# A change to a kernel

A Trainium2 kernel in raw Bass. Each change is traced through the code before it is run; then its result is given, and at the end why.

## The inputs

From the reference program:

~~~python
D_MODEL = 1024
BATCH = 1
SEQ = 1024
DEPTH = 1
ROPE_THETA = 10000.0
EPS = 1e-6
Q_BLOCK = 128
MLA_HEADS = 4
MLA_Q_RANK = 256
MLA_KV_RANK = 256
MLA_NOPE_DIM = 128
MLA_ROPE_DIM = 64
MLA_V_DIM = 128
DIFF_HEADS = 4
DIFF_QK_DIM = 64
DIFF_V_DIM = 2 * DIFF_QK_DIM
MIX_WIDTH = MLA_HEADS * MLA_V_DIM + DIFF_HEADS * DIFF_V_DIM
IN_SPLITS = (MLA_Q_RANK, MLA_KV_RANK, MLA_ROPE_DIM,
             DIFF_HEADS * 2 * DIFF_QK_DIM, DIFF_HEADS * 2 * DIFF_QK_DIM, DIFF_HEADS * DIFF_V_DIM)
IN_COLS = sum(IN_SPLITS)
N_GROUPS = 4
EXPERTS_PER_GROUP = 8
N_EXPERTS = N_GROUPS * EXPERTS_PER_GROUP
TOP_K = 2
D_EXPERT = 512
MOE_BLOCK = 128
CHUNK = 64
N_MIXERS = 2
CONV_WIDTH = 3
N_HEADS = 16
HEAD_DIM = D_MODEL // N_HEADS
LEFT_CHUNKS = 8
BAND = (LEFT_CHUNKS + 1) * CHUNK
MAX_REL_DIST = 256
N_REL = 2 * MAX_REL_DIST + 1
D_FF = (((8 * D_MODEL + 2) // 3 + 255) // 256) * 256
N_CONV_LAYERS = (DEPTH + N_MIXERS - 1) // N_MIXERS
N_ATTN_LAYERS = DEPTH // N_MIXERS
N_ADA = 6
def setup_inputs(seed=0):
    out = dict(first_inputs(seed))
    for name, value in second_inputs(seed + 1).items():
        if name != "x":
            out[name + "_2"] = value
    return out
def setup_inputs(seed=0):
    import zlib
    import numpy as np
    out = dict(_drawn_inputs(seed))
    spreads = {}
    factors = {'norm1_g': 8.0,
     'q_a_norm_g': 8.0,
     'w_q_up': 2.856,
     'kv_a_norm_g': 8.0,
     'lambda_q1': 8.0,
     'lambda_k1': 2.744,
     'lambda_q2': 200.0,
     'lambda_k2': 2.971,
     'subln_g': 8.0,
     'norm2_g': 4.373,
     'b_router_group': 8.0,
     'b_router_expert': 8.0,
     'norm_gains_2': 3.707}
    for name, (base, spread) in spreads.items():
        noise = np.random.default_rng([zlib.crc32(name.encode()), seed]).standard_normal(out[name].shape)
        drawn = base * np.exp(spread * noise) if base else spread * noise
        out[name] = __import__('jax').numpy.asarray(drawn.astype(out[name].dtype))
    for name, factor in factors.items():
        out[name] = (out[name] * factor).astype(out[name].dtype)
    return out
~~~

## The kernel

This version passes the check below. Parts that the changes do not touch are left out, as marked.

~~~python
from contextlib import ExitStack
import numpy as np
import concourse.bass as bass
from concourse import mybir
ALU = mybir.AluOpType
ACT = mybir.ActivationFunctionType
F32 = mybir.dt.float32
F32R = mybir.dt.float32r
U32 = mybir.dt.uint32
AX_X = mybir.AxisListType.X
ds = bass.ds
P = 128
T = 1024
D = 1024
NT = T // P
KD = D // P
HALF = 512
EPS = 1e-6
QR, KVR, NOPE, ROPE, VD = 256, 256, 128, 64, 128
HEADS = 4
DQK = 64
QH = NOPE + ROPE
# ... lines 23 to 26 left out
GROUPS, PER_GROUP = 4, 8
EXPERTS = GROUPS * PER_GROUP
FE = 512
# ... lines 30 to 32 left out
MAX_BLOCKS = 48
# ... lines 34 to 39 left out
def sems(nc, g, names):
    made = [nc.alloc_semaphore(n) for n in names.split()]
    g.sems += made
    return made
# ... lines 44 to 46 left out
    g.sems = []
def load_constants(nc, g, a):
# ... lines 49 to 52 left out
    with ExitStack() as ctx:
        const_in, rows_in, lam_in, rows_clear, turned, vec_ready, prod, lam_sum, lam_exp, ones_ready = sems(nc, g, "const_in rows_in lam_in rows_clear turned vec_ready prod lam_sum lam_exp ones_ready")
# ... lines 55 to 60 left out
        g.col = {}
        n_rows = 0
        with nc.Block() as block:
# ... lines 64 to 90 left out
            def _(dve):
# ... lines 92 to 101 left out
                dve.scalar_tensor_tensor(out=g.neg_lam[:], in0=lame[:, 1:2], scalar=-LAMBDA_INIT,
                                         in1=lame[:, 0:1], op0=ALU.add, op1=ALU.subtract).then_inc(lam_sum, 1)
                dve.wait_ge(turned, 2)
                dve.tensor_copy(g.vcol[:], pv[:]).then_inc(vec_ready, 1)
def sum_columns(pe, out, acc, ones):
    for j in range(KD):
        o = pe.matmul(out[:, j:j + 1], acc[:, j * P:(j + 1) * P], ones[:, 0:1], start=True, stop=True)
    return o
def sum_rows(pe, out, acc, ones):
    for h in range(2):
# ... lines 112 to 125 stand in the diff
            @block.sync
# ... lines 127 to 141 stand in the diff
            def _(dve):
                dve.wait_ge(c_ready, 1)
                for s in range(2):
                    for k in range(KD):
                        if k % (KD // 2) == 0:
                            dve.wait_ge(sec_in[2 * s + k // (KD // 2)], 16)
                        if k == 0:
                            dve.tensor_scalar(acc[:, s, :], sec[:, s, k, :], g.cond[:, 0, 0:1], None, ALU.mult).then_inc(part, 1)
                        else:
                            dve.wait_ge(part, KD * s + k)
# ... lines 152 to 163 left out
def partial_modulation(nc, g, block, ctx, tag, w, b, cond, first, count, at):
    part_in0, part_in1, bias_in, part, scaled, seen, biased, acc_out = sems(
        nc, g, " ".join(tag + s for s in "part_in0 part_in1 bias_in part scaled seen biased acc_out".split()))
    part_in = (part_in0, part_in1)
    rows = ctx.enter_context(nc.sbuf_tensor(tag + "mrows", [P, 2, D], F32))
    acc = ctx.enter_context(nc.sbuf_tensor(tag + "macc", [P, 2, D], F32))
    bias = ctx.enter_context(nc.sbuf_tensor(tag + "mbias", [1, D], F32))
    w_v = w[0].rearrange("(p k) n -> p k n", k=KD)
    @block.gpsimd
    def _(pool):
        def load(i, k):
            pool.dma_start(rows[:, k % 2, :], w_v[:, k, ds((i + first) * D, D)]).then_inc(part_in[k % 2], 16)
        def section(i, first_one=False, last=False):
# ... lines 177 to 197 left out
            pool.dma_start(g.acc_dram[ds(i + at, 1)].squeeze(0), acc[:, 1, :]).then_inc(acc_out, 16)
# ... lines 199 to 201 left out
        with pool.Fori(1, count - 1) as i:
            section(i)
        section(count - 1, last=True)
        pool.wait_ge(acc_out, 16 * count)
def three_passes(pe, out, stat, mov, start, stop):
# ... lines 207 to 218 stand in the diff
        rows = ctx.enter_context(nc.sbuf_tensor(tag + "rows", [P, 2, D], F32)) if keep is not None else None
        full = ctx.enter_context(nc.sbuf_tensor(tag + "full", [P, 2, T], F32)) if split is not None else None
        pt = ctx.enter_context(nc.psum_tensor(tag + "pt", [P, 2, T], F32))
# ... lines 222 to 234 stand in the diff
                with act.Fori(0, KD // 2) as i:
                    for b in range(2):
                        act.wait_ge(turned, 2 * i + b + 3)
                        if split is not None:
                            act.wait_ge(low, 2 * i + b + 1)
                        to = full[:, b:b + 1, :] if split is not None else out_t[:, ds(2 * i + b, 1), :]
                        act.activation(to, pt[:, b:b + 1, :], ACT.Identity,
                                       bias=g.b_col[:, ds(2 * i + b, 1)], scale=g.a_col[:, ds(2 * i + b, 1)]).then_inc(turned_free, 1)
            @block.vector
            def _(dve):
                dve.scalar_tensor_tensor(out=g.a_col[:], in0=mod[:, 8:16], scalar=1.0, in1=gain, op0=ALU.add, op1=ALU.mult)
# ... lines 246 to 299 left out
def rope_rotate(dve, out, ps, g, tmp, rows, step, k0):
    dve.tensor_tensor(tmp[0:rows, 0, :], ps[0:rows, :], g.cs[0:rows, 0, :], ALU.mult)
    for q in range(rows // 32):
        o = dve.tensor_tensor(tmp[32 * q:32 * q + 32, 1, :], ps[32 * (q ^ 1):32 * (q ^ 1) + 32, :],
                              g.cs[32 * q:32 * q + 32, 1, :], ALU.mult)
    o.then_inc(step, 1)
    dve.wait_ge(step, k0 + 1)
    return dve.tensor_tensor(out, tmp[0:rows, 0, :], tmp[0:rows, 1, :], ALU.add)
def latents(nc, g, a, w, w_in, ahead):
    with ExitStack() as ctx:
        proj, raw, squared, ssq, rooted, recip_r, lat_done, ps_free, rope_step = sems(nc, g, "l_proj l_raw l_squared l_ssq l_rooted l_recip l_done l_ps_free l_rope")
        raws = ctx.enter_context(nc.sbuf_tensor("l_raw", [P, 4, T], F32))
        sqs = g.dmix
        root = ctx.enter_context(nc.sbuf_tensor("l_root", [P, 2, T], F32))
        rinv = ctx.enter_context(nc.sbuf_tensor("l_rinv", [P, 2, T], F32))
        tmp = ctx.enter_context(nc.sbuf_tensor("l_tmp", [P, 2, T], F32))
        ps = ctx.enter_context(nc.psum_tensor("l_ps", [P, 2, T], F32))
        pss = ctx.enter_context(nc.psum_tensor("l_pss", [P, 2, T], F32))
        with nc.Block() as block:
            @block.sync
            def _(sp):
                ahead(sp)
# ... lines 322 to 327 stand in the diff
                        pe.wait_ge(ps_free, c - 1)
                    for h in range(2):
# ... lines 330 to 343 stand in the diff
                    act.wait_ge(proj, c + 1)
                    act.activation(raws[:, c, :], ps[:, c % 2, :], ACT.Copy).then_inc(raw, 1)
# ... lines 346 to 358 stand in the diff
                    dve.wait_ge(recip_r, j + 1)
# ... lines 360 to 365 stand in the diff
        for j, c0 in enumerate((DQ0, DK0, DV0)):
            sp.dma_start(w[:, :, j * P:(j + 1) * P], win[:, :, ds(c0 + h * P, P)]).then_inc(w_in, 16)
    else:
        wq = a["w_q_up"][0].rearrange("(k p) n -> p k n", p=P)
        wkv = a["w_kv_up"][0].rearrange("(k p) n -> p k n", p=P)
        sp.dma_start(w[:, :, 0:QH], wq[:, :, ds(h * QH, QH)]).then_inc(w_in, 16)
        sp.dma_start(w[:, :, QH:], wkv[:, :, ds(h * KVH, KVH)]).then_inc(w_in, 16)
def attention(nc, g, a, tag, diff, w, w_in, beside, ahead=None):
    maps = 2 if diff else 1
    scale = float(DQK if diff else QH) ** -0.5
    kin = KD if diff else QR // P
    uses = (2 + NT, 1 + NT) if diff else (2 + NT // 2, 2 + NT // 2)
    n_proj = 3 if diff else 4
    with ExitStack() as ctx:
# ... lines 380 to 384 left out
        def sb(name, shape):
            return ctx.enter_context(nc.sbuf_tensor(tag + name, shape, F32))
# ... lines 387 to 392 left out
        tmp = pr if diff else e[:, :, 0, :]
# ... lines 394 to 400 left out
        ps = [ctx.enter_context(nc.psum_tensor(tag + f"ps{i}", [P, T], F32)) for i in range(2)]
# ... lines 402 to 406 left out
        with nc.Block() as block:
# ... lines 408 to 418 left out
            def _(pe):
# ... lines 420 to 423 left out
                with pe.Fori(0, HEADS) as h:
# ... lines 425 to 466 left out
                    def turn(i):
                        pe.wait_ge(probs, NT * h + i + 1)
                        pe.wait_ge(t_free, NT * h + i + 1)
                        src = pr[:, i % 2, :] if diff else e[:, i % 2, 0, :]
# ... lines 471 to 489 left out
            def _(act):
# ... lines 491 to 496 left out
                with act.Fori(0, HEADS) as h:
# ... lines 498 to 524 left out
                    for i in range(NT):
                        for m in range(maps):
# ... lines 527 to 530 left out
                            act.activation(e[:, i % 2, m, :], ps[buf][:], ACT.Exp, bias=nm[:, i % 2, m:m + 1], scale=scale,
                                           accum_out=sm[:, i % 2, m:m + 1]).then_inc(expd, 1)
# ... lines 533 to 602 left out
def head_norm(nc, g, mix_b):
# ... lines 604 to 606 left out
    with ExitStack() as ctx:
        acc_in0, acc_in1, acc_in2, acc_in3, sec_ps, sec_out, squared, summed, rooted, inv, done, high, low = sems(
# ... lines 609 to 611 left out
        sq = ctx.enter_context(nc.sbuf_tensor("hn_sq", [P, 2, T], F32))
        root = ctx.enter_context(nc.sbuf_tensor("hn_root", [P, 2, T], F32))
        gs = ctx.enter_context(nc.sbuf_tensor("hn_gs", [P, 1], F32))
        ps = ctx.enter_context(nc.psum_tensor("hn_ps", [P, 2, T], F32))
        pm = ctx.enter_context(nc.psum_tensor("hn_pm", [P, 2, D], F32))
        with nc.Block() as block:
# ... lines 618 to 650 left out
            def _(pe):
                def section(i):
# ... lines 653 to 655 left out
                    add = sum_rows if sections[i][1] else sum_columns
# ... lines 657 to 670 left out
            def _(dve):
                dve.tensor_scalar(gs[:], g.col["sub_g"], 1.0 - LAMBDA_INIT, None, ALU.mult).then_inc(inv, 1)
                for h in range(HEADS):
                    dve.wait_ge(rooted, h + 1)
                    dve.reciprocal(root[:, h % 2, :], root[:, h % 2, :]).then_inc(inv, 1)
                    dve.wait_ge(inv, h + 2)
                    dve.scalar_tensor_tensor(out=g.dmix[:, h, :], in0=g.dmix[:, h, :], scalar=gs[:], in1=root[:, h % 2, :],
                                             op0=ALU.mult, op1=ALU.mult).then_inc(done, 1)
# ... lines 679 to 690 stand in the diff
        junk = ctx.enter_context(nc.sbuf_tensor(tag + "junk", [P, D], F32)) if gain is not None else None
# ... lines 692 to 701 stand in the diff
                for k in range(KD):
                    if k >= 2:
                        sp.wait_ge(low, k - 1)
# ... lines 705 to 722 stand in the diff
                    for k in range(KD):
                        if r == 0:
                            pe.wait_ge(low, k + 1)
                        for m in range(4):
                            n = 4 * r + m
                            if r == 1 and k == 0:
                                pe.wait_ge(scaled, m + 1)
                            for h in range(2):
                                cols = slice(h * HALF, (h + 1) * HALF)
                                o = three_passes(pe, ps[:, m, cols], [x[:, n * P:(n + 1) * P] for x in src(k)],
                                                 [x[:, k, cols] for x in w], k == 0, k == KD - 1)
                            if k == KD - 1:
                                o.then_inc(done, 1)
            @block.scalar
            def _(act):
                for k in range(KD):
                    act.wait_ge(raw_in[k % 2], 16 * (k // 2 + 1))
                    act.activation(w[0][:, k, :], raw[:, k % 2, :], ACT.Copy).then_inc(high, 1)
                def square_x(n):
# ... lines 742 to 748 stand in the diff
                        if n:
                            act.wait_ge(squared, n)
                        act.activation(junk[:], ps[:, n % 4, :], ACT.Square, accum_out=ss[:, 0, n:n + 1]).then_inc(squared, 1)
                        act.wait_ge(squared, n + 1)
                        act.activation(ss[:, 1, n:n + 1], ss[:, 0, n:n + 1], ACT.Sqrt, bias=g.eps[:], scale=1.0 / D).then_inc(rooted, 1)
# ... lines 754 to 757 left out
            def _(dve):
# ... lines 759 to 762 left out
                if gain is not None:
                    dve.wait_ge(gain_in, 16)
                    dve.tensor_tensor(gr[:], gr[:], gate, ALU.mult).then_inc(gg, 1)
                    dve.wait_ge(gg, 1)
                    row = gr[:]
                for n in range(NT):
                    if gain is None:
                        dve.wait_ge(done, n + 1)
                        dve.tensor_tensor(t[:, n % 2, :], ps[:, n % 4, :], row, ALU.mult).then_inc(scaled, 1)
                    else:
                        dve.wait_ge(rooted, n + 1)
                        dve.reciprocal(ss[:, 2, n:n + 1], ss[:, 1, n:n + 1]).then_inc(inv, 1)
                        dve.wait_ge(inv, n + 1)
# ... lines 776 to 783 stand in the diff
    wr, br, iota = sb("wr", [P, KD, GROUPS + EXPERTS]), sb("br", [P, GROUPS + EXPERTS]), sb("iota", [P, MAX_BLOCKS])
    tri, tok = sb("tri", [P, P]), sb("tok", [P, NT])
    def load(sp):
        sp.dma_start(wr[:, :, 0:GROUPS], a["w_router_group"][0].rearrange("(k p) n -> p k n", p=P)).then_inc(w_in, 16)
        sp.dma_start(wr[:, :, GROUPS:], a["w_router_expert"][0].rearrange("(k p) n -> p k n", p=P)).then_inc(w_in, 16)
        sp.dma_start(br[:, 0:GROUPS], a["b_router_group"][0].partition_broadcast(P)).then_inc(b_in, 16)
        sp.dma_start(br[:, GROUPS:], a["b_router_expert"][0].partition_broadcast(P)).then_inc(b_in, 16)
        sp.dma_start(iota[:], a["const_iota"][0].partition_broadcast(P)).then_inc(c_in, 16)
        sp.dma_start(tri[:], a["const_before"]).then_inc(c_in, 16)
        sp.dma_start(tok[:], a["const_token"]).then_inc(c_in, 16)
# ... lines 794 to 800 stand in the diff
        wr, br, iota, tri, tok = consts
        lg = sb("lg", [P, NT, NL])
        gl = sb("gl", [P, NT, 8])
        gm = sb("gm", [P, NT, 8])
# ... lines 805 to 820 left out
        one = sb("one", [P, EXPERTS])
        sel = sb("sel", [P, NT, EXPERTS])
        dst = sb("dst", [P, 2, NT])
        cmp = sb("cmp", [1, MAX_BLOCKS, EXPERTS])
# ... lines 825 to 830 stand in the diff
        prt = ctx.enter_context(nc.psum_tensor("r_prt", [P, MAX_BLOCKS], F32))
        NE = NT * EXPERTS
        with nc.Block() as block:
            @block.sync
            def _(sp):
                sp.wait_ge(pads, 1)
                sp.dma_start(g.row_token.rearrange("(p n) a -> p (n a)", p=P), zero[:]).then_inc(zeroed, 16)
                sp.wait_ge(scattered, 16 * 2 * NT)
                sp.dma_start(rt[:], g.row_token.rearrange("(n p) a -> n (p a)", p=P)).then_inc(table_in, 16)
                sp.wait_ge(table_in, 16)
# ... lines 841 to 849 stand in the diff
                bv = both[:].rearrange("p n e -> p (n e)")
                pe.matmul(pp[:, 0:NE], tri[:], bv, start=True, stop=True).then_inc(prefix, 1)
                pe.matmul(pn[:, 0:NE], g.ones[:], bv, start=True, stop=True).then_inc(prefix, 1)
                pe.wait_ge(table_in, 16)
# ... lines 854 to 859 stand in the diff
            @block.vector
            def _(dve):
                count = [0]
                def seq(o):
                    count[0] += 1
                    o.then_inc(step, 1)
                    dve.wait_ge(step, count[0])
                def bc(x, n):
                    return x.unsqueeze(2).broadcast_to([P, NT, n])
                dve.memset(zero[:], 0.0).then_inc(pads, 1)
# ... lines 870 to 950 left out
def experts(nc, g, a):
    with ExitStack() as ctx:
# ... lines 953 to 957 left out
        def sb(name, shape, dt=F32):
            return ctx.enter_context(nc.sbuf_tensor("e_" + name, shape, dt))
# ... lines 960 to 965 left out
        sg = sb("sg", [P, 2, FE])
# ... lines 967 to 972 left out
        py = ctx.enter_context(nc.psum_tensor("e_py", [P, D], F32))
# ... lines 974 to 979 left out
        with nc.Block() as block:
            @block.sync
            def _(sp):
                def expert(j):
                    return sp.value_load(g.blocks[0:1, ds(j, 1)], min_val=0, max_val=EXPERTS - 1)
                def load_gu(j, b):
                    ex = expert(j)
# ... lines 987 to 989 left out
                def load_d(j, b):
                    ex = expert(j)
# ... lines 992 to 1099 left out
            def _(act):
                def silu(j, b):
# ... lines 1102 to 1128 left out
def combine(nc, g, a):
    with ExitStack() as ctx:
        x_in, x_out, fg_in, rows_in0, rows_in1, rows_in2, rows_in3, first, added, squared, rooted, inv, normed, x_sq = sems(
# ... lines 1132 to 1135 left out
        junk = ctx.enter_context(nc.sbuf_tensor("c_junk", [P, 2, D], F32))
        ss = ctx.enter_context(nc.sbuf_tensor("c_ss", [P, 3, NT], F32))
# ... lines 1138 to 1191 left out
def short_conv(nc, g, a, h_t, y_t):
    with ExitStack() as ctx:
        asked, raw_in0, raw_in1, raw_in2, high, low, used, c_out, u_done, t1, t2, t3, freed, y_high, y_low, halo = sems(
            nc, g, "s_asked s_raw_in0 s_raw_in1 s_raw_in2 s_high s_low s_used s_c_out s_u_done s_t1 s_t2 s_t3 s_freed s_y_high s_y_low s_halo")
        raw_in = (raw_in0, raw_in1, raw_in2)
        raw = ctx.enter_context(nc.sbuf_tensor("s_raw", [P, 3, KD, P], F32))
# ... lines 1198 to 1201 left out
        ps = [ctx.enter_context(nc.psum_tensor(f"s_ps{i}", [P, 1, T], F32)) for i in range(3)]
# ... lines 1203 to 1205 left out
        with nc.Block() as block:
# ... lines 1207 to 1251 left out
            def _(dve):
# ... lines 1253 to 1260 left out
                def chunk(f, last):
# ... lines 1262 to 1282 left out
                    dve.tensor_copy(y_t[0][:, ds(f, 1), :], t[:, 1:2, :]).then_inc(y_high, 1)
                    dve.wait_ge(y_high, f + 1)
                    dve.tensor_tensor(y_t[1][:, ds(f, 1), :], t[:, 1:2, :], y_t[0][:, ds(f, 1), :].bitcast(F32), ALU.subtract).then_inc(y_low, 1)
# ... lines 1286 to 1288 left out
                with dve.Fori(0, KD - 1) as f:
                    chunk(f, False)
                chunk(KD - 1, True)
def feed_forward(nc, g, a, out):
    NH = NT // 2
# ... lines 1294 to 1307 stand in the diff
        w = [sb(f"w{j}", [P, 2, D], F32R) for j in range(2)]
        sg = sb("sg", [P, 2, TH])
        y = sb("y", [P, 2, TH])
        r = sb("r", [P, 2, D])
        gr = sb("gr", [P, D])
        ss = sb("ss", [P, 6, NH])
        ps = ctx.enter_context(nc.psum_tensor("f_ps", [P, NH, 2, HALF], F32))
# ... lines 1315 to 1330 stand in the diff
                            sp.dma_start(raw[:, s, :].rearrange("p (k n) -> p k n", k=KD), w_up[:, :, s, ds(f * P, P)]).then_inc(raw_in[s], 16)
                    with sp.Fori(0, KF // 2) as f:
                        for s in range(2):
                            sp.wait_ge(low, PIECES * h + 2 * KF + 2 * f + s + 1)
# ... lines 1335 to 1342 stand in the diff
                pe.sem_inc(turned, 2)
                with pe.Fori(0, 2) as h:
                    pe.wait_ge(scaled, NH * h + 1)
                    for k in range(KD):
                        pe.wait_ge(staged, KD * h + k + 1)
                        pe.wait_ge(full_done, KD * h + k + 1)
                        for n in range(NH):
                            o = pe.transpose(ps[:, 0, k % 2, n * P:(n + 1) * P], sg[:, k % 2, n * P:(n + 1) * P], g.ident[:])
                        o.then_inc(turned, 1)
                    with pe.Fori(0, KF) as f:
                        pe.wait_ge(h_low, KD * h + KD)
# ... lines 1354 to 1375 left out
            def _(act):
# ... lines 1377 to 1382 left out
                with act.Fori(0, 2) as h:
# ... lines 1384 to 1387 left out
                    for k in range(KD):
# ... lines 1389 to 1391 left out
                        act.activation(y[:, k % 2, :], ps[:, 0, k % 2, :], ACT.Identity, bias=g.b_col[:, k:k + 1],
                                       scale=g.a_col[:, k:k + 1]).then_inc(full_done, 1)
# ... lines 1394 to 1410 left out
            def _(dve):
                dve.sem_inc(low, 2)
                dve.sem_inc(acted, 1)
                dve.sem_inc(scaled, 1)
                dve.scalar_tensor_tensor(out=g.a_col[:], in0=g.mod2[:, 1, 8:16], scalar=1.0, in1=g.col["g2"], op0=ALU.add, op1=ALU.mult)
                dve.tensor_copy(g.b_col[:], g.mod2[:, 1, 0:8]).then_inc(ab, 1)
                dve.wait_ge(gain_in, 16)
                dve.tensor_tensor(gr[:], gr[:], g.gate2[:, 1, :], ALU.mult).then_inc(gg, 1)
                dve.wait_ge(gg, 1)
                def rest(j_in_half, h, s):
                    dve.wait_ge(high, PIECES * h + j_in_half + 1)
                    dve.tensor_tensor(w[1][:, s, :], raw[:, s, :], w[0][:, s, :].bitcast(F32), ALU.subtract).then_inc(low, 1)
# ... lines 1423 to 1436 stand in the diff
                            dve.tensor_copy(h_t[0][:, k - 1, :], y[:, (k - 1) % 2, :]).then_inc(h_high, 1)
                            dve.wait_ge(h_high, KD * h + k)
                            dve.tensor_tensor(h_t[1][:, k - 1, :], y[:, (k - 1) % 2, :], h_t[0][:, k - 1, :].bitcast(F32),
                                              ALU.subtract).then_inc(h_low, 1)
                    with dve.Fori(0, KF) as f:
                        rest(2 * f + 2, h, 0)
                        dve.wait_ge(h_low, KD * h + KD)
                        dve.wait_ge(silu, KF * h + f + 2)
                        dve.wait_ge(used, PIECES * h + 2 * f + 4)
                        dve.tensor_tensor(y[:, 0, :], sg[:, 0, :], pu, ALU.mult).then_inc(acted, 1)
                        dve.wait_ge(acted, KF * h + f + 2)
                        rest(2 * f + 3, h, 1)
                        dve.tensor_copy(a_t[0][:, ds(f, 1), :], y[:, 0:1, :]).then_inc(a_high, 1)
                        dve.wait_ge(a_high, KF * h + f + 1)
                        dve.tensor_tensor(a_t[1][:, ds(f, 1), :], y[:, 0:1, :], a_t[0][:, ds(f, 1), :].bitcast(F32),
# ... lines 1452 to 1455 left out
                    for n in range(NH):
                        dve.wait_ge(rooted, NH * h + n + 1)
                        dve.reciprocal(ss[:, 5, n:n + 1], ss[:, 4, n:n + 1]).then_inc(inv2, 1)
                        dve.wait_ge(inv2, NH * h + n + 1)
# ... lines 1460 to 1466 stand in the diff
    with ExitStack() as ctx:
        g.sems = []
        def sb(name, shape, dt=F32):
            return ctx.enter_context(nc.sbuf_tensor(name, shape, dt))
        g.ident = sb("ident", [P, P])
        g.ones = sb("ones", [P, P])
        g.eps = sb("eps", [P, 1])
# ... lines 1474 to 1476 left out
        g.mod = sb("mod", [P, 2, 16])
        g.mod2 = sb("mod2", [P, 2, 16])
        g.ss = sb("ss", [P, NT])
# ... lines 1480 to 1488 left out
        g.x_dram = nc.dram_tensor("x_rows", [T, D], F32, kind="Internal").ap()
# ... lines 1490 to 1492 left out
            return [where.enter_context(nc.sbuf_tensor(f"{name}{j}", [P, chunks, T], F32R)) for j in range(2)]
        with ExitStack() as first:
            g.gate = first.enter_context(nc.sbuf_tensor("gate", [P, 2, D], F32))
            with ExitStack() as mixed:
# ... lines 1497 to 1512 stand in the diff
                    with ExitStack() as mla:
                        g.lat = mla.enter_context(nc.sbuf_tensor("lat", [P, 4, T], F32))
                        g.kpe = mla.enter_context(nc.sbuf_tensor("kpe", [ROPE, T], F32))
                        w_mla = mla.enter_context(nc.sbuf_tensor("w_mla", [P, QR // P, QH + KVH], F32))
                        with lat_w:
                            latents(nc, g, a, w_lat, lat_in, lambda sp: load_head(sp, a, w_mla, mla_in, False, 0))
                        attention(nc, g, a, "am_", False, w_mla, mla_in, (a["w_ada"], a["b_ada"], g.cond[:, 0, :], 2, 4, 0),
                                  ahead=lambda sp: load_head(sp, a, w_diff, diff_in, True, 0))
                    attention(nc, g, a, "ad_", True, w_diff, diff_in, (a["ada_w_2"], a["ada_b_2"], g.cond[:, 1, :], 0, 6, 4))
                    mix_b = pair(mixed, "mix_b", HEADS)
                    head_norm(nc, g, mix_b)
                    clear_sems(nc, g)
# ... lines 1525 to 1531 stand in the diff
                consts, load_router = router_constants(nc, x1, a, *router_in)
                norm_transposed(nc, g, "n2_", g.col["norm2_g"], g.mod[:, 1, :], out_t=g.ht, keep=g.xn_dram, ahead=load_router)
                route(nc, g, consts, *router_in)
            clear_sems(nc, g)
            experts(nc, g, a)
            hidden = ExitStack()
            h_t = [hidden.enter_context(nc.sbuf_tensor(f"h2_{j}", [P, KD, T], F32R, side="right")) for j in range(2)]
            with nc.sbuf_tensor("x2_rows", [P, NT, D], F32) as g.x:
                combine(nc, g, a)
                norm_transposed(nc, g, "n3_", g.col["g0"], g.mod2[:, 0, :], split=h_t)
        with ExitStack() as conv:
# ... lines 1543 to 1552 stand in the diff
    ang = inv.astype(np.float32)[:, None] * np.arange(T, dtype=np.float32)[None, :]
    cos, sin = np.cos(ang).astype(np.float32), np.sin(ang).astype(np.float32)
    rope = np.zeros((2, P, T), np.float32)
    for q in range(P // half):
        rope[0, q * half:(q + 1) * half] = cos
        rope[1, q * half:(q + 1) * half] = sin if q % 2 else -sin
    return {
        "const_rope": rope,
        "const_ident": np.eye(P, dtype=np.float32),
        "const_before": np.triu(np.ones((P, P), np.float32), 1),
# ... lines 1563 to 1586 left out
~~~

## The check

Each version is built for the chip and then run in the instruction-level simulator with its race detector on. The run must end, and the outputs must be finite and agree with the reference within bounds. A version can fail by a data race, a semaphore race, a deadlock, NaN or inf, wrong values, a read of memory that it has not written, or a refusal by the build. The simulator fills memory that was never written with NaN and refuses most reads of bytes that still belong to an earlier tile. The race detector takes semaphore waits and drains, with what follows from them, as order. Queue order serves between TensorE's matmuls and transposes, except in the row-tile case below; on another engine it does not order a compute instruction's write after an earlier compute instruction's read, whatever the distance. It also counts as data races, when nothing orders them, two engines on one PSUM bank and 32-partition quadrant, reads included; two matmuls from different row tiles of one tiling mode into one bank and quadrant; and two Pool instructions in which different Q7 cores both read or both write the same 16 partitions, the cores being counted from each operand's start partition. A wait on an engine's compute instruction covers its earlier compute instructions. Most reads of SBUF or PSUM bytes last written under another tensor's name are refused, padding included.

## Change 1, to the kernel above

~~~diff
--- before.py
+++ after.py
@@ -112,14 +112,15 @@
         cols = slice(h * HALF, (h + 1) * HALF)
         o = pe.matmul(out[:, cols], ones[:], acc[:, cols], start=True, stop=True)
     return o
-def first_modulation(nc, g, a, ahead):
+def first_modulation(nc, g, a):
     with ExitStack() as ctx:
-        c_in, bias_in, c_ready, sec_in0, sec_in1, sec_in2, sec_in3, part, summed, col_ps, col_out = sems(
-            nc, g, "m_c_in m_bias_in m_c_ready m_sec_in0 m_sec_in1 m_sec_in2 m_sec_in3 m_part m_summed m_col_ps m_col_out")
+        x_in, sq, c_in, bias_in, c_ready, sec_in0, sec_in1, sec_in2, sec_in3, part, summed, col_ps, col_out = sems(
+            nc, g, "m_x_in m_sq m_c_in m_bias_in m_c_ready m_sec_in0 m_sec_in1 m_sec_in2 m_sec_in3 m_part m_summed m_col_ps m_col_out")
         sec_in = (sec_in0, sec_in1, sec_in2, sec_in3)
         ct = ctx.enter_context(nc.sbuf_tensor("m_ct", [P, 2, KD], F32))
         sec = ctx.enter_context(nc.sbuf_tensor("m_sec", [P, 2, KD, D], F32))
         bias, acc = g.dmix[0:1, 0:2, :], g.dmix[:, 2:4, :]
+        junk = ctx.enter_context(nc.sbuf_tensor("m_junk", [P, D], F32))
         pcol = ctx.enter_context(nc.psum_tensor("m_pcol", [P, 2 * KD], F32))
         w_v = a["w_ada"][0].rearrange("(p k) n -> p k n", k=KD)
         with nc.Block() as block:
@@ -127,15 +128,20 @@
             def _(sp):
                 for i, c in enumerate((a["c"], a["c_2"])):
                     sp.dma_start(ct[:, i, :], c[0].rearrange("(p k) -> p k", k=KD)).then_inc(c_in, 16)
+                sp.dma_start(g.x[:], a["x"][0].rearrange("(n p) d -> p n d", p=P)).then_inc(x_in, 16)
                 for q in range(4):
                     s, k = q // 2, q % 2 * (KD // 2)
                     sp.dma_start(sec[:, s, k:k + KD // 2, :], w_v[:, k:k + KD // 2, s * D:(s + 1) * D]).then_inc(sec_in[q], 16)
                 sp.dma_start(bias, a["b_ada"][0:1, 0:2 * D].rearrange("a (s n) -> a s n", s=2)).then_inc(bias_in, 16)
-                ahead(sp)
             @block.scalar
             def _(act):
                 act.wait_ge(c_in, 32)
                 act.activation(g.cond[:], ct[:], ACT.Silu).then_inc(c_ready, 1)
+                act.wait_ge(x_in, 16)
+                for n in range(NT):
+                    if n:
+                        act.wait_ge(sq, n)
+                    act.activation(junk[:], g.x[:, n, :], ACT.Square, accum_out=g.ss[:, n:n + 1]).then_inc(sq, 1)
                 act.wait_ge(col_ps, 1)
                 act.activation(g.mod[:, 0, :], pcol[:], ACT.Copy).then_inc(col_out, 1)
             @block.vector
@@ -207,12 +213,11 @@
     for n, (i, j) in enumerate(((0, 0), (1, 0), (0, 1))):
         o = pe.matmul(out, stat[i], mov[j], start=start and n == 0, stop=stop and n == 2)
     return o
-def norm_transposed(nc, g, tag, gain, mod, out_t=None, split=None, keep=None, x_in=None, ahead=None):
+def norm_transposed(nc, g, tag, gain, mod, out_t=None, split=None, keep=None, ahead=None):
     with ExitStack() as ctx:
-        sq, root, rstd_ready, ab, staged, turned, turned_free, row_ready, row_out0, row_out1, high, low = sems(
-            nc, g, " ".join(tag + s for s in "sq root rstd_ready ab staged turned turned_free row_ready row_out0 row_out1 high low".split()))
+        root, rstd_ready, ab, staged, turned, turned_free, row_ready, row_out0, row_out1, high, low = sems(
+            nc, g, " ".join(tag + s for s in "root rstd_ready ab staged turned turned_free row_ready row_out0 row_out1 high low".split()))
         row_out = (row_out0, row_out1)
-        junk = ctx.enter_context(nc.sbuf_tensor(tag + "junk", [P, D], F32))
         rs = ctx.enter_context(nc.sbuf_tensor(tag + "rs", [P, NT], F32))
         rstd = ctx.enter_context(nc.sbuf_tensor(tag + "rstd", [P, NT], F32))
         stage = ctx.enter_context(nc.sbuf_tensor(tag + "stage", [P, 2, NT, P], F32))
@@ -222,13 +227,6 @@
         with nc.Block() as block:
             @block.scalar
             def _(act):
-                if x_in is not None:
-                    act.wait_ge(x_in, 16)
-                    for n in range(NT):
-                        if n:
-                            act.wait_ge(sq, n)
-                        act.activation(junk[:], g.x[:, n, :], ACT.Square, accum_out=g.ss[:, n:n + 1]).then_inc(sq, 1)
-                    act.wait_ge(sq, NT)
                 act.activation(rs[:], g.ss[:], ACT.Sqrt, bias=g.eps[:], scale=1.0 / D).then_inc(root, 1)
                 act.wait_ge(ab, 1)
                 act.sem_inc(turned_free, 2)
@@ -322,6 +320,13 @@
             @block.tensor
             def _(pe):
                 pe.wait_ge(w_in, 16)
+                def sum_squares(j):
+                    pe.wait_ge(squared, 2 * j + 2)
+                    for h in range(2):
+                        for c in range(2):
+                            o = pe.matmul(pss[:, j, h * HALF:(h + 1) * HALF], g.ones[:], sqs[:, 2 * j + c, h * HALF:(h + 1) * HALF],
+                                          start=(c == 0), stop=(c == 1))
+                    o.then_inc(ssq, 1)
                 for c in range(5):
                     m = P if c < 4 else ROPE
                     if c >= 2:
@@ -330,14 +335,9 @@
                         for k in range(KD):
                             o = pe.matmul(ps[0:m, c % 2, h * HALF:(h + 1) * HALF], w[:, k, c * P:c * P + m],
                                           g.ht[:, k, h * HALF:(h + 1) * HALF], start=(k == 0), stop=(k == KD - 1))
+                        if h == 0 and c % 2 == 0 and c >= 2:
+                            sum_squares(c // 2 - 1)
                     o.then_inc(proj, 1)
-                for j in range(2):
-                    pe.wait_ge(squared, 2 * j + 2)
-                    for h in range(2):
-                        for c in range(2):
-                            o = pe.matmul(pss[:, j, h * HALF:(h + 1) * HALF], g.ones[:], sqs[:, 2 * j + c, h * HALF:(h + 1) * HALF],
-                                          start=(c == 0), stop=(c == 1))
-                    o.then_inc(ssq, 1)
             @block.scalar
             def _(act):
                 for c in range(4):
@@ -346,13 +346,13 @@
                     act.wait_ge(raw, c + 1)
                     act.sem_inc(ps_free, 1)
                     act.activation(sqs[:, c, :], raws[:, c, :], ACT.Square).then_inc(squared, 1)
-                for j in range(2):
-                    act.wait_ge(ssq, j + 1)
-                    act.activation(root[:, j, :], pss[:, j, :], ACT.Sqrt, bias=g.eps[:], scale=1.0 / QR).then_inc(rooted, 1)
+                    if c == 2:
+                        act.wait_ge(ssq, 1)
+                        act.activation(root[:, 0, :], pss[:, 0, :], ACT.Sqrt, bias=g.eps[:], scale=1.0 / QR).then_inc(rooted, 1)
+                act.wait_ge(ssq, 2)
+                act.activation(root[:, 1, :], pss[:, 1, :], ACT.Sqrt, bias=g.eps[:], scale=1.0 / QR).then_inc(rooted, 1)
             @block.vector
             def _(dve):
-                dve.wait_ge(proj, 5)
-                rope_rotate(dve, g.kpe[:], ps[:, 0, :], g, tmp, ROPE, rope_step, 0).then_inc(lat_done, 1)
                 for j, gain in enumerate(("q_g", "kv_g")):
                     dve.wait_ge(rooted, j + 1)
                     dve.reciprocal(rinv[:, j, :], root[:, j, :]).then_inc(recip_r, 1)
@@ -360,6 +360,8 @@
                     for c in range(2):
                         dve.scalar_tensor_tensor(out=g.lat[:, 2 * j + c, :], in0=raws[:, 2 * j + c, :], scalar=g.col[gain][:, c:c + 1],
                                                  in1=rinv[:, j, :], op0=ALU.mult, op1=ALU.mult).then_inc(lat_done, 1)
+                dve.wait_ge(proj, 5)
+                rope_rotate(dve, g.kpe[:], ps[:, 0, :], g, tmp, ROPE, rope_step, 0).then_inc(lat_done, 1)
 def load_head(sp, a, w, w_in, diff, h):
     if diff:
         win = a["w_in"][0].rearrange("(k p) n -> p k n", p=P)
@@ -679,12 +681,12 @@
                 for h in range(HEADS):
                     dve.wait_ge(high, h + 1)
                     dve.tensor_tensor(mix_b[1][:, h, :], g.dmix[:, h, :], mix_b[0][:, h, :].bitcast(F32), ALU.subtract).then_inc(low, 1)
-def project_rows(nc, g, tag, src, w_dram, gate, x_from, x_to, x_keep=None, gain=None):
+def project_rows(nc, g, tag, src, w_dram, gate, x_from, x_keep, x_to=None, gain=None):
     with ExitStack() as ctx:
-        raw_in0, raw_in1, x_in0, x_in1, x_out0, x_out1, gain_in, gg, high, low, done, squared, rooted, inv, scaled, added, x_sq = sems(
-            nc, g, " ".join(tag + s for s in ("raw_in0 raw_in1 x_in0 x_in1 x_out0 x_out1 gain_in gg high low done squared rooted inv "
+        raw_in0, raw_in1, x_in, x_out, gain_in, gg, high, low, done, squared, rooted, inv, scaled, added, x_sq = sems(
+            nc, g, " ".join(tag + s for s in ("raw_in0 raw_in1 x_in x_out gain_in gg high low done squared rooted inv "
                                               "scaled added x_sq").split()))
-        raw_in, x_in, x_out = (raw_in0, raw_in1), (x_in0, x_in1), (x_out0, x_out1)
+        raw_in = (raw_in0, raw_in1)
         raw = ctx.enter_context(nc.sbuf_tensor(tag + "raw", [P, 2, D], F32))
         w = [ctx.enter_context(nc.sbuf_tensor(tag + f"w{j}", [P, KD, D], F32R)) for j in range(2)]
         gr = ctx.enter_context(nc.sbuf_tensor(tag + "gr", [P, D], F32)) if gain is not None else None
@@ -692,10 +694,7 @@
         x2 = ctx.enter_context(nc.sbuf_tensor(tag + "x2", [P, D], F32))
         ss = ctx.enter_context(nc.sbuf_tensor(tag + "ss", [P, 3, NT], F32))
         t = ctx.enter_context(nc.sbuf_tensor(tag + "t", [P, 2, D], F32))
-        xr = None if x_keep is not None else ctx.enter_context(nc.sbuf_tensor(tag + "xr", [P, 2, D], F32))
         ps = ctx.enter_context(nc.psum_tensor(tag + "ps", [P, 4, D], F32))
-        def x_tile(n):
-            return x_keep[:, n, :] if x_keep is not None else xr[:, n % 2, :]
         with nc.Block() as block:
             @block.sync
             def _(sp):
@@ -705,18 +704,12 @@
                     sp.dma_start(raw[:, k % 2, :], w_dram[k * P:(k + 1) * P, :]).then_inc(raw_in[k % 2], 16)
                 if gain is not None:
                     sp.dma_start(gr[:], gain.partition_broadcast(P)).then_inc(gain_in, 16)
-                for n in range(NT):
-                    if n >= 2:
-                        sp.wait_ge(x_out[n % 2], 16 * (n // 2))
-                        sp.wait_ge(x_sq, n - 1)
-                    sp.dma_start(x_tile(n), x_from[n * P:(n + 1) * P, :]).then_inc(x_in[n % 2], 16)
-                    if n >= 1:
-                        sp.wait_ge(added, n)
-                        sp.dma_start(x_to[(n - 1) * P:n * P, :], x_tile(n - 1)).then_inc(x_out[(n - 1) % 2], 16)
-                sp.wait_ge(added, NT)
-                sp.dma_start(x_to[(NT - 1) * P:, :], x_tile(NT - 1)).then_inc(x_out[(NT - 1) % 2], 16)
-                for b in range(2):
-                    sp.wait_ge(x_out[b], 8 * NT)
+                sp.dma_start(x_keep[:], x_from.rearrange("(n p) d -> p n d", p=P)).then_inc(x_in, 16)
+                if x_to is not None:
+                    for n in range(NT):
+                        sp.wait_ge(added, n + 1)
+                        sp.dma_start(x_to[n * P:(n + 1) * P, :], x_keep[:, n, :]).then_inc(x_out, 16)
+                    sp.wait_ge(x_out, 16 * NT)
             @block.tensor
             def _(pe):
                 for r in range(2):
@@ -742,7 +735,7 @@
                     act.wait_ge(added, n + 1)
                     if n:
                         act.wait_ge(x_sq, n)
-                    act.activation(x2[:], x_tile(n), ACT.Square, accum_out=g.ss[:, n:n + 1]).then_inc(x_sq, 1)
+                    act.activation(x2[:], x_keep[:, n, :], ACT.Square, accum_out=g.ss[:, n:n + 1]).then_inc(x_sq, 1)
                 for n in range(NT):
                     if gain is not None:
                         act.wait_ge(done, n + 1)
@@ -776,8 +769,8 @@
                         dve.scalar_tensor_tensor(out=t[:, n % 2, :], in0=ps[:, n % 4, :], scalar=ss[:, 2, n:n + 1], in1=row,
                                                  op0=ALU.mult, op1=ALU.mult).then_inc(scaled, 1)
                     dve.wait_ge(scaled, n + 1)
-                    dve.wait_ge(x_in[n % 2], 16 * (n // 2 + 1))
-                    dve.tensor_tensor(x_tile(n), x_tile(n), t[:, n % 2, :], ALU.add).then_inc(added, 1)
+                    dve.wait_ge(x_in, 16)
+                    dve.tensor_tensor(x_keep[:, n, :], x_keep[:, n, :], t[:, n % 2, :], ALU.add).then_inc(added, 1)
 def router_constants(nc, where, a, w_in, b_in, c_in):
     def sb(name, shape):
         return where.enter_context(nc.sbuf_tensor("r_" + name, shape, F32))
@@ -794,7 +787,7 @@
     return (wr, br, iota, tri, tok), load
 def route(nc, g, consts, w_in, b_in, c_in):
     with ExitStack() as ctx:
-        logit, pads, step, ex, prefix, scattered, zeroed, table_in, table_t, done = sems(nc, g, "r_logit r_pads r_step r_ex r_prefix r_scattered r_zeroed r_table_in r_table_t r_done")
+        logit_t, logit_row, logit, pads, step, ex, prefix, scattered, zeroed, table_in, table_t, done = sems(nc, g, "r_logit_t r_logit_row r_logit r_pads r_step r_ex r_prefix r_scattered r_zeroed r_table_in r_table_t r_done")
         def sb(name, shape, dt=F32):
             return ctx.enter_context(nc.sbuf_tensor("r_" + name, shape, dt))
         NL = GROUPS + EXPERTS
@@ -825,6 +818,8 @@
         blk = sb("blk", [1, MAX_BLOCKS + 1])
         zero = sb("zero", [P, MAX_BLOCKS])
         rt = sb("rt", [MAX_BLOCKS, P])
+        lt = sb("lt", [NL, T])
+        plt = ctx.enter_context(nc.psum_tensor("r_plt", [NL, 2, HALF], F32))
         pl = ctx.enter_context(nc.psum_tensor("r_pl", [P, NT, 64], F32))
         pp = ctx.enter_context(nc.psum_tensor("r_pp", [P, HALF], F32))
         pn = ctx.enter_context(nc.psum_tensor("r_pn", [P, HALF], F32))
@@ -841,9 +836,13 @@
             @block.tensor
             def _(pe):
                 pe.wait_ge(w_in, 32)
+                for hf in range(2):
+                    for k in range(KD):
+                        o = pe.matmul(plt[:, hf, :], wr[:, k, :], g.ht[:, k, hf * HALF:(hf + 1) * HALF], start=(k == 0), stop=(k == KD - 1))
+                    o.then_inc(logit_t, 1)
+                pe.wait_ge(logit_row, 2)
                 for n in range(NT):
-                    for k in range(KD):
-                        o = pe.matmul(pl[:, n, 0:NL], g.ht[:, k, n * P:(n + 1) * P], wr[:, k, :], start=(k == 0), stop=(k == KD - 1))
+                    o = pe.transpose(pl[:, n, 0:NL], lt[:, n * P:(n + 1) * P], g.ident[0:NL, 0:NL])
                 o.then_inc(logit, 1)
                 pe.wait_ge(ex, 2)
                 pe.wait_ge(c_in, 48)
@@ -854,6 +853,9 @@
                 pe.transpose(prt[:], rt[:], g.ident[0:MAX_BLOCKS, 0:MAX_BLOCKS]).then_inc(table_t, 1)
             @block.scalar
             def _(act):
+                for hf in range(2):
+                    act.wait_ge(logit_t, hf + 1)
+                    act.activation(lt[:, hf * HALF:(hf + 1) * HALF], plt[:, hf, :], ACT.Copy).then_inc(logit_row, 1)
                 act.wait_ge(ex, 1)
                 act.activation(gd[:], gd[:], ACT.Exp).then_inc(done, 1)
                 act.activation(dl[:], dl[:], ACT.Exp).then_inc(done, 1)
@@ -1294,14 +1296,14 @@
     TH = T // 2
     PIECES = 3 * KF
     with ExitStack() as ctx:
-        names = ("raw_in0 raw_in1 high low used x_in x_out gain_in gg root inv staged turned full_done h_high h_low silu acted a_high "
+        names = ("raw_in0 raw_in1 high low used x_out gain_in gg root inv staged turned full_done h_high h_low silu acted a_high "
                  "a_low down squared rooted inv2 scaled added ab")
-        (raw_in0, raw_in1, high, low, used, x_in, x_out, gain_in, gg, root, inv, staged, turned, full_done, h_high, h_low, silu, acted,
+        (raw_in0, raw_in1, high, low, used, x_out, gain_in, gg, root, inv, staged, turned, full_done, h_high, h_low, silu, acted,
          a_high, a_low, down, squared, rooted, inv2, scaled, added, ab) = sems(nc, g, " ".join("f_" + s for s in names.split()))
         raw_in = (raw_in0, raw_in1)
         def sb(name, shape, dt=F32):
             return ctx.enter_context(nc.sbuf_tensor("f_" + name, shape, dt))
-        x = sb("x", [P, NH, D])
+        x = g.x
         h_t = [sb(f"h{j}", [P, KD, TH], F32R) for j in range(2)]
         a_t = [sb(f"a{j}", [P, KF, TH], F32R) for j in range(2)]
         raw = sb("raw", [P, 2, D])
@@ -1315,16 +1317,12 @@
         pg, pu = ps[:, 0, 0, :], ps[:, 0, 1, :]
         w_up = a["ffn_w_gate_up_2"][0].rearrange("(k p) (s n) -> p k s n", p=P, s=2)
         w_down = a["ffn_w_down_2"][0].rearrange("(f p) n -> f p n", p=P)
-        x_rows = g.x_dram.rearrange("(h n p) d -> h p n d", p=P, h=2)
-        out_rows = out[0].rearrange("(h n p) d -> h p n d", p=P, h=2)
+        out_rows = out[0].rearrange("(n p) d -> p n d", p=P)
         with nc.Block() as block:
             @block.sync
             def _(sp):
                 sp.dma_start(gr[:], a["norm_gains_2"][0, 3].partition_broadcast(P)).then_inc(gain_in, 16)
-                sp.sem_inc(x_out, 16)
                 with sp.Fori(0, 2) as h:
-                    sp.wait_ge(x_out, 64 * h + 16)
-                    sp.dma_start(x[:], x_rows[ds(h, 1)].squeeze(0)).then_inc(x_in, 16)
                     with sp.Fori(0, KF) as f:
                         for s in range(2):
                             sp.wait_ge(low, PIECES * h + 2 * f + s + 1)
@@ -1335,8 +1333,8 @@
                             sp.dma_start(raw[:, s, :], w_down[ds(2 * f + s, 1)].squeeze(0)).then_inc(raw_in[s], 16)
                     for n in range(NH):
                         sp.wait_ge(added, NH * h + n + 1)
-                        sp.dma_start(out_rows[ds(h, 1), :, n, :].squeeze(0), x[:, n, :]).then_inc(x_out, 16)
-                sp.wait_ge(x_out, 16 + 128)
+                        sp.dma_start(out_rows[:, ds(NH * h + n, 1), :], x[:, ds(NH * h + n, 1), :]).then_inc(x_out, 16)
+                sp.wait_ge(x_out, 16 * NT)
             @block.tensor
             def _(pe):
                 pe.sem_inc(used, 2)
@@ -1423,14 +1421,13 @@
                 with dve.Fori(0, 2) as h:
                     for s in range(2):
                         rest(s, h, s)
-                    dve.wait_ge(x_in, 16 * h + 16)
                     dve.wait_ge(root, h + 1)
                     dve.reciprocal(ss[:, 2, :], ss[:, 1, :]).then_inc(inv, 1)
                     dve.wait_ge(inv, h + 1)
                     for k in range(KD + 1):
                         if k < KD:
                             dve.wait_ge(turned, KD * h + k + 1)
-                            dve.tensor_tensor(sg[:, k % 2, :].rearrange("p (n q) -> p n q", n=NH), x[:, :, k * P:(k + 1) * P],
+                            dve.tensor_tensor(sg[:, k % 2, :].rearrange("p (n q) -> p n q", n=NH), x[:, ds(NH * h, NH), k * P:(k + 1) * P],
                                               ss[:, 2, :].unsqueeze(2).broadcast_to([P, NH, P]), ALU.mult).then_inc(staged, 1)
                         if k >= 1:
                             dve.wait_ge(full_done, KD * h + k + 2)
@@ -1460,7 +1457,8 @@
                         dve.scalar_tensor_tensor(out=r[:, 0, :].rearrange("p (c n) -> p c n", c=2), in0=ps[:, n], scalar=ss[:, 5, n:n + 1],
                                                  in1=gr[:].rearrange("p (c n) -> p c n", c=2), op0=ALU.mult, op1=ALU.mult).then_inc(scaled, 1)
                         dve.wait_ge(scaled, NH * h + n + 2)
-                        dve.tensor_tensor(x[:, n, :], x[:, n, :], r[:, 0, :], ALU.add).then_inc(added, 1)
+                        xn = x[:, ds(NH * h + n, 1), :]
+                        dve.tensor_tensor(xn, xn, r[:, 0:1, :], ALU.add).then_inc(added, 1)
                         dve.wait_ge(added, NH * h + n + 1)
 def build(nc, a, out, stop=None):
     g = Program()
@@ -1497,16 +1495,15 @@
                 with ExitStack() as early:
                     g.cs = early.enter_context(nc.sbuf_tensor("cos_sin", [P, 2, T], F32, side="right"))
                     load_constants(nc, g, a)
-                    x_in, lat_in, mla_in, diff_in = sems(nc, g, "x_in lat_in mla_in diff_in")
+                    lat_in, mla_in, diff_in = sems(nc, g, "lat_in mla_in diff_in")
                     w_diff = early.enter_context(nc.sbuf_tensor("w_diff", [P, KD, 3 * P], F32, side="right"))
                     g.dmix = early.enter_context(nc.sbuf_tensor("dmix", [P, HEADS, T], F32, side="right"))
                     g.ht = early.enter_context(nc.sbuf_tensor("ht", [P, KD, T], F32, side="right"))
                     lat_w = ExitStack()
                     w_lat = lat_w.enter_context(nc.sbuf_tensor("w_lat", [P, KD, DQ0], F32, side="right"))
                     with nc.sbuf_tensor("x_in_rows", [P, NT, D], F32) as g.x:
-                        first_modulation(nc, g, a, lambda sp: sp.dma_start(
-                            g.x[:], a["x"][0].rearrange("(n p) d -> p n d", p=P)).then_inc(x_in, 16))
-                        norm_transposed(nc, g, "n1_", g.col["norm1_g"], g.mod[:, 0, :], out_t=g.ht, x_in=x_in,
+                        first_modulation(nc, g, a)
+                        norm_transposed(nc, g, "n1_", g.col["norm1_g"], g.mod[:, 0, :], out_t=g.ht,
                                         ahead=lambda sp: sp.dma_start(
                                             w_lat[:], a["w_in"][0].rearrange("(k p) n -> p k n", p=P)[:, :, 0:DQ0]).then_inc(lat_in, 16))
                     g.mix_a = pair(mixed, "mix_a", HEADS)
@@ -1525,7 +1522,7 @@
                 x1 = ExitStack()
                 g.x = x1.enter_context(nc.sbuf_tensor("x1_rows", [P, NT, D], F32, side="right"))
                 project_rows(nc, g, "po_", lambda k: [x[:, k % HEADS, :] for x in (g.mix_a if k < HEADS else mix_b)],
-                             a["w_out"][0], g.gate[:, 0, :], a["x"][0], g.x_dram, x_keep=g.x)
+                             a["w_out"][0], g.gate[:, 0, :], a["x"][0], g.x, x_to=g.x_dram)
             with x1:
                 g.ht = x1.enter_context(nc.sbuf_tensor("ht_moe", [P, KD, T], F32, side="right"))
                 router_in = sems(nc, g, "r_w_in r_b_in r_c_in")
@@ -1543,10 +1540,13 @@
             y_t = pair(conv, "y2_", KD)
             with hidden:
                 short_conv(nc, g, a, h_t, y_t)
+            x4 = ExitStack()
+            g.x = x4.enter_context(nc.sbuf_tensor("x4_rows", [P, NT, D], F32, side="right"))
             project_rows(nc, g, "pc_", lambda k: [x[:, k, :] for x in y_t], a["conv_w_out_2"][0], g.gate2[:, 0, :],
-                         g.x_dram, g.x_dram, gain=a["norm_gains_2"][0, 1])
+                         g.x_dram, g.x, gain=a["norm_gains_2"][0, 1])
         clear_sems(nc, g)
-        feed_forward(nc, g, a, out)
+        with x4:
+            feed_forward(nc, g, a, out)
 def constants():
     half = ROPE // 2
     inv = np.float32(10000.0) ** (-np.arange(0, ROPE, 2, dtype=np.float32) / np.float32(ROPE))
~~~

### Trace

1. Hunks in order.
- `first_modulation`: drops `ahead`, adds semaphores `x_in` and `sq` and `m_junk` (4 KiB), loads `g.x`, and squares on ScalarE into `g.ss`.
- `norm_transposed`: drops the squares, `junk`, `sq` and `x_in`.
- `latents`: PE `sum_squares(j)` moves into the projection loop (`pss`), the first Sqrt moves to `c == 2`, and the rope moves last on VectorE.
- `project_rows`: `xr` is gone, there is one load into `x_keep`, the store is optional, and `x_in`/`x_out` become single.
- `route`: adds `plt` (PSUM), `lt` (SBUF), `logit_t` and `logit_row`; the logits are computed transposed and turned back.
- `feed_forward`: `x = g.x` with 8 tiles; `x_in`, its load and the `x_out` priming go.
- `build`: new arguments, and `x4_rows` on the right side.

2. `first_modulation`. SP issues `c` (two), `x`, four sections, then bias. ScalarE waits `c_in` 32, then `x_in` 16, from one DMA. Trip n=0 writes `junk` and `g.ss[:,0]`; n=1 waits `sq` 1; n=7 waits `sq` 7. VectorE needs only `c_ready`, `sec_in` and `bias_in` from other engines, so `col_ps` cannot depend on the squares. No cycle.

3. Is `g.ss` ordered before the Sqrt into `rs`, with `act.wait_ge(sq, NT)` gone? The read is now in a later block. The passing `n2_` call has this same shape: `x_sq` ends `project_rows` and the next block reads `g.ss` at once. Here, too, a block end lies between. `g.x` as read by VectorE follows ScalarE's `x_in` wait and that block end.

4. Space in `first_modulation`: `m_sec` 64, `m_junk` 4, x 32, `w_lat` 8·576·4 = 18, `ht` 32, `dmix` 16, `w_diff` 12, `cs` 8, `gate` 8, and `gate2` 8 if it has the shape its uses imply. That is 202 KiB plus small tensors. The Trainium skill's SBUF page gives about 208 KiB usable, so it fits with roughly 3 KiB over. The allocations at 1480 to 1488 are left out.

5. `latents`, PE. `c`=0,1 give `proj` 1,2. `c`=2 waits `ps_free` 1, runs h=0, then `sum_squares(0)` waits `squared` 2, which needs `proj` 2 only. h=1 then gives `proj` 3. `c`=3 waits `ps_free` 2. `c`=4 waits `ps_free` 3, h=0, then `squared` 4, which needs ScalarE past `c`=3.
ScalarE at `c`=2 waits `ssq` 1, issued before `proj` 3. It then goes on to `proj` 4. No loop closes.
The `o` inside `sum_squares` is local, so `proj` still rides on the h=1 matmul.

6. Banks there: `ps` has 4 and `pss` has 4. ScalarE reads `pss[:,0]` while PE may write `ps`; those are different banks. `c`=4 overwrites `ps[:,0]` after `ps_free` 3, which follows the `raw` 3 wait. PE groups interleave only across different banks, so `start` clears nothing needed. The rope waits `proj` 5 before reading `ps[:,0]`, and `tmp` has no other user in view.

7. `project_rows`: removed waits are `x_out`, `x_sq` and `added` on SP before reloads. Each tile now has its own slot, so no reload exists. VectorE writes tile n once, after `x_in` 16 and `scaled` n+1. ScalarE and the store read it after `added` n+1. The total on `x_out` is 8·16 = 128 = `16 * NT`.

8. Does `t[:, n % 2]` lose order? At tile 2, the write into `t[:,0]` follows add(0)'s read. VectorE passed `wait_ge(scaled, 2)` at tile 1, on an instruction issued after add(0); a wait on an engine's compute instruction covers its earlier compute instructions. Closed without the old `x_in` waits.

9. Data in `project_rows`: `po_` reads `a["x"][0]`, keeps it in `x1_rows` and stores `x_dram`, as `combine` expects. `pc_` reads `x_dram` and keeps `x4_rows` without storing; the only printed later reader was the removed load in `feed_forward`. Both rearranges map row n·128+p to `[p, n]`.

10. `pc_` space: raw 8, w 64, `gr` 4, `junk` 4, `x2` 4, `t` 8, `y_t` 64, `x4` 32, `gate2` 8 = 196 KiB plus small. `hidden` closes before `x4` opens, both on the right; `conv` closes on the left.

11. `route` PSUM: `plt` [36,2,512] 2 banks, `pl` 8·64·4 = 2048 B 1 bank, `pp` 1, `pn` 1, `prt` 1: six. The matmul has stationary `wr[:, k, :]` [128,36] and moving [128,512], giving [36,512] in one bank. ScalarE copies half 0 while PE writes half 1, in the other bank. The eight transposes take [36,128] with a 36×36 identity to [128,36], after `logit_row` 2, so all of `lt` read has been written. All start at row 0, so no two row tiles share the bank. VectorE's `logit` wait sits on the last. The columns read stay 0:36 of each 64.

12. `route` values: the k order of the sum is unchanged and the operands stay F32. The turn only moves values, as for the row table. ScalarE meets `logit_t` 1, 2 before `ex`, and `ex` depends on `logit`, in the same direction.

13. `feed_forward` indices: h=0 reads tiles 0..3, h=1 reads 4..7 by `ds(NH * h, NH)`. The operand [P,4,128] matches the broadcast and the `sg` view. `xn` and `r[:, 0:1, :]` are both [P,1,1024]. `out_rows[:, ds(NH*h+n,1), :]` matches `x` and the old `(h n p)` order. Tiles are never rewritten after their store, so the removed `64 * h + 16` wait guarded only the reused buffer. The final `x_out` is 128, with no priming.

14. Does removing `x_in` free another hazard at h=1? `ss[:,2,:]` is rewritten after many VectorE waits on later instructions (`added` 4). `r[:,0]` is rewritten after each `added` wait. ScalarE's norm lines are left out, and the diff leaves them untouched; `root` feeding `ss[:,1,:]` fits `g.ss`, written in `pc_`.

15. `feed_forward` space, KF = 2816/128 = 22, in bytes: `h_t` 32768, `a_t` 90112, `raw` 8192, `w` 16384, `sg` 4096, `y` 4096, `r` 8192, `gr` 4096, `ss` 96, `x4` 32768, `gate2` 8192: 208992. Against about 212,800, about 3,800 B remain. `ident` and `ones` take 1024, `mod` and `mod2` 256, `eps`, `g.ss`, `cond`, `a_col`, `b_col` under 200. About 2,300 B are left for columns, block ids and token weights at unseen lines, which are about 1,500 bytes. It fits, tightly.

16. Weighing: no order, count or shape fault was found. The riskiest new access is VectorE's read of `x4_rows` in `feed_forward` without a wait, closed by the add's end in the previous block and `clear_sems`. The main remaining risk is the SBUF total in step 15. The forecast is a pass.

Verdict before the run: it passes the check (chance of passing: 80 in 100).

### Result

The version passed the check.

## Why change 1 passed

A near version failed with a semaphore race:

~~~text
SemaphoreRace: DVE (I-5739) waits for semaphore $167 pc_x_in0 >= 16, which can be met by SP (I-5226) (incremented it to 16) and also by SP (I-5232) (incremented it to 64): on hardware the wait may pass after either.
~~~

From that version to this one:

~~~diff
--- before.py
+++ after.py
@@ -684,8 +684,8 @@
 def project_rows(nc, g, tag, src, w_dram, gate, x_from, x_keep, x_to=None, gain=None):
     with ExitStack() as ctx:
-        raw_in0, raw_in1, x_in0, x_in1, x_out0, x_out1, gain_in, gg, high, low, done, squared, rooted, inv, scaled, added, x_sq = sems(
-            nc, g, " ".join(tag + s for s in ("raw_in0 raw_in1 x_in0 x_in1 x_out0 x_out1 gain_in gg high low done squared rooted inv "
+        raw_in0, raw_in1, x_in, x_out, gain_in, gg, high, low, done, squared, rooted, inv, scaled, added, x_sq = sems(
+            nc, g, " ".join(tag + s for s in ("raw_in0 raw_in1 x_in x_out gain_in gg high low done squared rooted inv "
                                               "scaled added x_sq").split()))
-        raw_in, x_in, x_out = (raw_in0, raw_in1), (x_in0, x_in1), (x_out0, x_out1)
+        raw_in = (raw_in0, raw_in1)
         raw = ctx.enter_context(nc.sbuf_tensor(tag + "raw", [P, 2, D], F32))
         w = [ctx.enter_context(nc.sbuf_tensor(tag + f"w{j}", [P, KD, D], F32R)) for j in range(2)]
@@ -705,14 +705,10 @@
                 if gain is not None:
                     sp.dma_start(gr[:], gain.partition_broadcast(P)).then_inc(gain_in, 16)
-                for n in range(NT):
-                    sp.dma_start(x_keep[:, n, :], x_from[n * P:(n + 1) * P, :]).then_inc(x_in[n % 2], 16)
-                    if n >= 1 and x_to is not None:
-                        sp.wait_ge(added, n)
-                        sp.dma_start(x_to[(n - 1) * P:n * P, :], x_keep[:, n - 1, :]).then_inc(x_out[(n - 1) % 2], 16)
+                sp.dma_start(x_keep[:], x_from.rearrange("(n p) d -> p n d", p=P)).then_inc(x_in, 16)
                 if x_to is not None:
-                    sp.wait_ge(added, NT)
-                    sp.dma_start(x_to[(NT - 1) * P:, :], x_keep[:, NT - 1, :]).then_inc(x_out[(NT - 1) % 2], 16)
-                    for b in range(2):
-                        sp.wait_ge(x_out[b], 8 * NT)
+                    for n in range(NT):
+                        sp.wait_ge(added, n + 1)
+                        sp.dma_start(x_to[n * P:(n + 1) * P, :], x_keep[:, n, :]).then_inc(x_out, 16)
+                    sp.wait_ge(x_out, 16 * NT)
             @block.tensor
             def _(pe):
@@ -774,5 +770,5 @@
                                                  op0=ALU.mult, op1=ALU.mult).then_inc(scaled, 1)
                     dve.wait_ge(scaled, n + 1)
-                    dve.wait_ge(x_in[n % 2], 16 * (n // 2 + 1))
+                    dve.wait_ge(x_in, 16)
                     dve.tensor_tensor(x_keep[:, n, :], x_keep[:, n, :], t[:, n % 2, :], ALU.add).then_inc(added, 1)
 def router_constants(nc, where, a, w_in, b_in, c_in):
~~~

The likeliest break was the input load in `project_rows`. With one buffer per tile, the waits that held back reloads go away, and nothing spaces loads that share a semaphore.

The near version issued eight loads with `.then_inc(x_in[n % 2], 16)`. For `pc_`, `x_to` is None, so `wait_ge(added, n)` was skipped too, and tiles 0, 2, 4 and 6 were all in flight on `pc_x_in0`. VectorE's wait for 16 could then be met by other loads' increments. The message names this: `$167 pc_x_in0 >= 16`, met by I-5226 and also by I-5232, at 64. The rule comes from the message. The Trainium skill's DMA page gives the hardware reason: engines finish independently, so DMAs sharing a semaphore can fill each other's count.

Here one `sp.dma_start(x_keep[:], ...).then_inc(x_in, 16)` is the only increment, and `dve.wait_ge(x_in, 16)` asks for all of it. The stores still share `x_out`, but only its full total, 8 × 16 = 128, is awaited.

The kernel before the change also alternated two semaphores. There `sp.wait_ge(x_out[n % 2], 16 * (n // 2))` held load n until tile n-2 had been added and stored, hence after its `x_in` wait. In the near version's `po_`, `wait_ge(added, n)` gave similar spacing; the message names only `pc_`. Behaviour on a chip: not run.

The trace in hindsight. The forecast was right. Step 7 came nearest: it lists the removed SP waits, takes a single load, and totals `x_out` at 128. It argues from buffer reuse, though, and never tests whether several DMAs in flight could meet one wait, which is the fault the near version shows. The sums recount: 202 KiB, 196 KiB, six PSUM banks, 208992 B with about 3,800 B left. The pass settles the space doubts of steps 4 and 15, which leaned on unseen allocations and an inferred `gate2` shape. Step 9's "as `combine` expects" and step 14's ScalarE norm lines also rested on left-out code. Step 16 ranked another access as riskiest.

To carry over. When a change gives each tile its own buffer and drops the reload waits, check for every DMA semaphore whether a second DMA can be in flight before an intermediate count is awaited without being ordered after the increments that make up that count, separately for each call whose optional arguments remove waits. One DMA with a wait for its full increment, or several with a wait only for the full total, is safe.
